# A change to a kernel

A Trainium2 kernel in raw Bass. Each change is traced through the code before it is run; then its result is given, and at the end why.

## The inputs

From the reference program:

~~~python
D_MODEL = 1024
BATCH = 1
SEQ = 2048
DEPTH = 1
DEC_BATCH = 8
DEC_SEQ = 8
PAST_LEN = 4096
PAGE_SIZE = 128
GLA_HEADS = 8
GLA_DK = 32
GLA_DV = 64
GLA_LOW_RANK = 16
GLA_GATE_NORM = 16.0
GLA_CHUNK = 64
SWA_HEADS = 8
SWA_KV_HEADS = 2
SWA_DIM = 64
WINDOW = 128
SWA_BLOCK = 128
MIX_WIDTH = GLA_HEADS * GLA_DV + SWA_HEADS * SWA_DIM
D_FF = -(-8 * D_MODEL // (3 * 256)) * 256
PLE_DIM = 256
EPS = 1e-6
IN_SPLITS = (GLA_HEADS * GLA_DK, GLA_HEADS * GLA_DK, GLA_HEADS * GLA_DV, GLA_HEADS * GLA_DV,
             GLA_LOW_RANK, SWA_HEADS * SWA_DIM, SWA_KV_HEADS * SWA_DIM, SWA_KV_HEADS * SWA_DIM)
D_IN = sum(IN_SPLITS)
kernel_name = "hymba_gla_swa_sink_alibi_decode_step"
_drawn_inputs = setup_inputs
def setup_inputs(seed: int = 0) -> dict:
    key = jax.random.key(seed)
    ks = jax.random.split(key, 24)
    f32 = jnp.float32
    def nrm(k, shape, scale):
        return jax.random.normal(k, shape, f32) * scale
    def gain(k, n):
        return 1.0 + 0.05 * jax.random.normal(k, (DEPTH, n), f32)
    w_buf = min(WINDOW, PAST_LEN)
    return {
        "x_prompt": nrm(ks[0], (BATCH, SEQ, D_MODEL), 1.0),
        "x_sample": nrm(ks[1], (DEC_BATCH, DEC_SEQ, D_MODEL), 1.0),
        "p_prompt": nrm(ks[2], (DEPTH, BATCH, SEQ, PLE_DIM), 1.0),
        "p_sample": nrm(ks[3], (DEPTH, DEC_BATCH, DEC_SEQ, PLE_DIM), 1.0),
        "state_gla": nrm(ks[4], (DEPTH, DEC_BATCH, GLA_HEADS, GLA_DK, GLA_DV), 0.5),
        "cache_swa_k": nrm(ks[5], (DEPTH, DEC_BATCH, w_buf, SWA_KV_HEADS, SWA_DIM), 1.0),
        "cache_swa_v": nrm(ks[6], (DEPTH, DEC_BATCH, w_buf, SWA_KV_HEADS, SWA_DIM), 1.0),
        "w_pre_mix": gain(ks[7], D_MODEL),
        "w_in": nrm(ks[8], (DEPTH, D_MODEL, D_IN), D_MODEL ** -0.5),
        "gla_gate_up": nrm(ks[9], (DEPTH, GLA_LOW_RANK, GLA_HEADS * GLA_DK), GLA_LOW_RANK ** -0.5),
        "gla_gate_b": nrm(ks[10], (DEPTH, GLA_HEADS * GLA_DK), 0.1),
        "gla_norm_w": gain(ks[11], GLA_DV),
        "swa_sinks": nrm(ks[12], (DEPTH, SWA_HEADS), 1.0),
        "w_out": nrm(ks[13], (DEPTH, MIX_WIDTH, D_MODEL), MIX_WIDTH ** -0.5),
        "w_post_mix": gain(ks[14], D_MODEL),
        "w_pre_ffn": gain(ks[15], D_MODEL),
        "w_gate": nrm(ks[16], (DEPTH, D_MODEL, D_FF), D_MODEL ** -0.5),
        "w_up": nrm(ks[17], (DEPTH, D_MODEL, D_FF), D_MODEL ** -0.5),
        "w_down": nrm(ks[18], (DEPTH, D_FF, D_MODEL), D_FF ** -0.5),
        "w_post_ffn": gain(ks[19], D_MODEL),
        "w_ple_gate": nrm(ks[20], (DEPTH, D_MODEL, D_MODEL), D_MODEL ** -0.5),
        "w_ple_proj": nrm(ks[21], (DEPTH, PLE_DIM, D_MODEL), PLE_DIM ** -0.5),
    }
def setup_inputs(seed=0):
    import zlib
    import numpy as np
    out = dict(_drawn_inputs(seed))
    spreads = {}
    factors = {'swa_sinks': 2.744}
    for name, (base, spread) in spreads.items():
        noise = np.random.default_rng([zlib.crc32(name.encode()), seed]).standard_normal(out[name].shape)
        drawn = base * np.exp(spread * noise) if base else spread * noise
        out[name] = __import__('jax').numpy.asarray(drawn.astype(out[name].dtype))
    for name, factor in factors.items():
        out[name] = (out[name] * factor).astype(out[name].dtype)
    return out
~~~

## The kernel

This version passes the check below. Parts that the changes do not touch are left out, as marked.

~~~python
from contextlib import ExitStack
import numpy as np
import concourse.bass as bass
from concourse import mybir
f32 = mybir.dt.float32
f32r = mybir.dt.float32r
u32 = mybir.dt.uint32
ACT = mybir.ActivationFunctionType
ALU = mybir.AluOpType
AX = mybir.AxisListType
P = 128
D_MODEL, SEQ, DEC_BATCH, DEC_SEQ, PLE_DIM, D_FF = 1024, 2048, 8, 8, 256, 2816
HEADS, DK, DV, LOW_RANK, KV_HEADS, SWA_DIM, WINDOW = 8, 32, 64, 16, 2, 64, 128
GATE_NORM, EPS = 16.0, 1e-6
CHUNKS = 4
LR_COLS, LR_SETS = 32, 4
PT = SEQ // CHUNKS
TILES = PT // P
NT = CHUNKS * TILES
DB = 2
NS = DEC_BATCH // DB
DT = DB * DEC_SEQ
# ... lines 23 to 28 left out
SCALE_G = DK ** -0.5
# ... lines 30 to 32 left out
LEVELS, DEC_LEVELS = 7, 3
SLOPES = [2.0 ** (-8.0 * (h + 1) / HEADS) for h in range(HEADS)]
ZQ, ZK, ZV, ZSQ, ZSK, ZSV, ZG, ZN = 0, 2, 4, 8, 12, 13, 14, 16
# ... lines 36 to 145 left out
SLOT, BEFORE, COUNT = [], [], []
# ... lines 147 to 200 left out
def tile_steps(kind, c, first, stride, tiles, gap=14):
    last = 0
    for i, t in enumerate(tiles):
        n = 16 if t < NT else 10
        off = gap * min(i, TILES) + 8 * max(0, i - TILES)
        for s in range(n):
            last = first + int((off + s) * stride)
            beside(kind, c, last, "tile", t, s)
    return last
# ... lines 210 to 298 left out
        self.sem, self.a, self.b = sem, a, b
    def at(self, t, k):
        return (t * self.a if t <= NT else NT * self.a + (t - NT) * self.b) + k
def level_index(t, l):
    return t * LEVELS + l if t < NT else NT * LEVELS + (t - NT) * DEC_LEVELS + l
def build(nc, A, O):
    ctx = ExitStack()
    with ctx:
        def sb(name, shape, dt=f32):
            return ctx.enter_context(nc.sbuf_tensor(name, shape, dt))
        def sem(name):
            return ctx.enter_context(nc.semaphore(name))
# ... lines 311 to 317 left out
        ident = sb("ident", [P, P])
        head_mask = sb("head_mask", [P, 4])
        pair_mask = sb("pair_mask", [P, 2])
        lev_mask = sb("lev_mask", [P, LEVELS, P // 2], u32)
# ... lines 322 to 331 left out
        S = sb("S", [P, 2, 4 * DV])
        Sd = sb("Sd", [P, DB, 2, 4 * DV])
        Sc = sb("Sc", [P, 2, DV])
        Sdc = sb("Sdc", [P, DB, 2, DV])
# ... lines 336 to 399 left out
        eg, ke, qe = r("eg", [P, 2, P]), r("ke", [P, 2, P]), r("qe", [P, 2, P])
# ... lines 401 to 406 left out
        sc = r("sc", [P, 2, 4, 2, P])
        pt = [sc[:, hf, :, :, :].rearrange("p m g k -> p (m g k)").rearrange("p (g n) -> p g n", g=2)
              for hf in range(2)]
        scd = put("R", sc_at, "scd", [P, P + DT])
        ptd = put("R", sc_at + 1024, "ptd", [P, 2 * P])
        ktok2 = put("R", sc_at + 4096, "ktok2", [P, DB, 2 * P])
# ... lines 413 to 420 left out
        ps = ctx.enter_context(nc.psum_tensor("ps", [P, 8, 512], f32))
# ... lines 422 to 429 left out
        def acc(g, c):
            return ps[:, 4 + 2 * (g % 2):6 + 2 * (g % 2), 0:HW] if wide(c) else ps[:, 5 + 2 * (g % 2), :]
        def banks(b, c, part=slice(0, P)):
            return ps[part, b:b + 2, 0:HW] if wide(c) else ps[part, b, :]
# ... lines 434 to 461 left out
        def spans(t):
            return [(0, slice(0, P))] if t < NT else \
                [(b, slice(DEC_SEQ * b, DEC_SEQ * b + DEC_SEQ)) for b in range(DB)]
        def split_blocks(ap, l):
            return ap.rearrange("p q (b two s) -> p q b two s", two=2, s=1 << l)
        def rows(g):
            return slice(DV * g, DV * g + DV)
        def score_bank(m, g):
            n = 2 * P * (m % 2)
            return ps[:, 4 + 2 * g, n:n + 2 * P].rearrange("p (h k) -> p h k", h=2)
        def head_mean(part, jj):
# ... lines 473 to 481 stand in the diff
        w_in = [sem(f"w_in{s}") for s in range(2)]
        w_hi, w_lod = sem("w_hi"), sem("w_lod")
        w_out = [sem(f"w_out{s}") for s in range(2)]
        w_parts = [sem(f"w_parts{s}") for s in range(3)]
        gd = sem("group_done")
        ev = [sem(f"evicted{s}") for s in range(2)]
        x_first = [sem(f"x_first{k}") for k in range(KM)]
        x_in = [sem(f"x_in{k}") for k in range(KM)]
        r_in = [sem(f"r_in{k}") for k in range(KM)]
        h_out = [sem(f"h_out{k}") for k in range(KM)]
        z_out = [sem(f"z_out{s}") for s in range(4)]
# ... lines 493 to 505 left out
        L, LD = LEVELS, DEC_LEVELS
        p_diff = Count(sem("p_diff"), 2 * L, 2 * LD)
# ... lines 508 to 516 left out
        v_lev = Count(sem("v_lev"), 3 * L, 3 * LD)
        v_put = Count(sem("v_put"), 2 * L, 2 * LD)
        v_den = Count(sem("v_den"), 2, 2)
        v_um = Count(sem("v_um"), 2, 2 * DB)
        a_q = Count(sem("a_q"), 0, 3)
        a_lev = Count(sem("a_lev"), L, LD)
        a_eg = Count(sem("a_eg"), 3, 1 + 2 * DB)
        a_vt = Count(sem("a_vt"), 1, 1)
        a_sv = Count(sem("a_sv"), 2, 2)
        a_kt = Count(sem("a_kt"), 1, 1)
        a_exp = Count(sem("a_exp"), HEADS + 1, 2)
        a_norm = Count(sem("a_norm"), HEADS, 1)
        a_pt = Count(sem("a_pt"), 4, 2)
# ... lines 530 to 532 left out
        t_lev = Count(sem("t_lev"), L, LD)
# ... lines 534 to 536 left out
        t_u = Count(sem("t_u"), 1, DB)
        t_pt = Count(sem("t_pt"), 2, 1)
# ... lines 539 to 577 left out
        loads = [(head_w[:], A["head_w"]), (ident[:], A["ident"]), (head_mask[:], A["head_mask"]),
# ... lines 579 to 584 left out
        def _(sp):
# ... lines 586 to 660 left out
            def load_state(s):
                sp.dma_start(vdec[:, :, :], A["cache_vr"][:, s * DB * P:(s + 1) * DB * P]
                             .rearrange("p (b n) -> p b n", b=DB)).then_inc(sv_in, 16)
                for hh in range(4):
                    r_ = slice(DK * hh, DK * hh + DK)
                    sp.dma_start(Sd[r_, :, :, DV * hh:DV * hh + DV].rearrange("p b q v -> p (b q) v"),
                                 A["state"][r_, s * DB * 2 * DV:(s + 1) * DB * 2 * DV]
                                 .rearrange("p (b v) -> p b v", v=DV)).then_inc(sv_in, 16)
                sp.dma_start(Sdc[:, :, :, :].rearrange("p b q v -> p (b q v)"),
                             A["state"][:, s * DB * 2 * DV:(s + 1) * DB * 2 * DV]).then_inc(sv_in, 16)
# ... lines 671 to 688 left out
            def tile(t, s):
# ... lines 690 to 699 left out
                if t == NT - 1:
# ... lines 701 to 703 left out
                    if s == 15:
                        sp.wait_ge(v_um.sem, v_um.at(t, 2))
                        sp.dma_start(O["state_p"], Sc[:, :, :]).then_inc(last_out, 16)
                if t >= NT:
# ... lines 708 to 711 left out
                    if s == 9:
                        sp.wait_ge(v_um.sem, v_um.at(t, 2 * DB))
                        sp.dma_start(O["state"][:, j * DB * 2 * DV:(j + 1) * DB * 2 * DV],
# ... lines 715 to 720 left out
            def step(what, *a):
# ... lines 722 to 731 left out
                elif what == "head" and a[2] == 0:
                    c, part, _ = a
                    if part == 0:
                        t = chunk_tiles(c)[-1]
                        sp.wait_ge(t_pv.sem, t_pv.at(t, 1))
                        sp.wait_ge(v_um.sem, v_um.at(t, 2 if t < NT else 2 * DB))
# ... lines 738 to 793 left out
        def _(gp):
# ... lines 795 to 828 left out
            def diagonal(t):
                w = tw(t)
                gp.wait_ge(a_sv.sem, a_sv.at(t, 1))
                if t_o.at(t, 0) > 0:
                    gp.wait_ge(t_o.sem, t_o.at(t, 0))
                TT(A_t[0:w, :, 0:w], ident[0:w, 0:w].rearrange("p (a i) -> p a i", a=1).broadcast_to([w, HEADS, w]),
                   lane(dsb[0:w, :], HEADS).broadcast_to([w, HEADS, w]), ALU.mult).then_inc(p_A.sem, 1)
            def queries(t):
# ... lines 837 to 840 left out
                TT(qe[:, :, 0:w], zs(t, ZQ, ZQ + 2), eg[:, :, 0:w], ALU.mult).then_inc(p_qe.sem, 1)
            def state(t):
                gp.wait_ge(t_o.sem, t_o.at(t, 1))
                gp.wait_ge(v_um.sem, v_um.at(t, 2))
                TT(S[:, :, :].rearrange("p q (h v) -> p q h v", h=4),
                   Sc[:, :, :].rearrange("p q (h v) -> p q h v", h=1).broadcast_to([P, 2, 4, DV]),
                   head_mask[:, :].rearrange("p (a h v) -> p a h v", a=1, v=1).broadcast_to([P, 2, 4, DV]), ALU.mult
# ... lines 848 to 888 left out
        def _(act):
# ... lines 890 to 896 left out
            def split(n):
# ... lines 898 to 903 left out
                A_(wh[s][:], w_raw[s][:], ACT.Copy).then_inc(w_hi, 1)
            def evict(n, i):
# ... lines 906 to 910 left out
                if u.kind == "z":
# ... lines 912 to 914 left out
                    A_(flat(zst[m % 4][:, 0:width(c)], c), acc(g, c), ACT.Copy, scale=scale).then_inc(ev[g % 2], 1)
                elif u.kind == "out":
                    A_(flat(mixO[:, m, 0:width(c)], c), acc(g, c), ACT.Copy).then_inc(ev[g % 2], 1)
# ... lines 918 to 922 left out
                elif u.kind == "dn":
                    if (16 * KM * c if not wide(c) else 0) > 0:
                        act.wait_ge(y_out, 16 * KM * c if not wide(c) else 0)
                    A_(flat(mF(c, m), c), acc(g, c), ACT.Copy).then_inc(ev[g % 2], 1)
                elif u.kind == "proj":
# ... lines 928 to 932 left out
                    A_(flat(dst, c), acc(g, c), ACT.Copy).then_inc(ev[g % 2], 1)
# ... lines 934 to 940 left out
            def late(c, f):
# ... lines 942 to 951 left out
                A_(dst[:, f % 4, :], tb[:, 0:width(c)], ACT.Copy, scale=0.5).then_inc(a_gh, 1)
# ... lines 953 to 986 left out
            def large(name, ks):
                kind, c = name[0], int(name[1])
                hi = split_at(name)[0]
                for k in ks:
# ... lines 991 to 999 left out
                    A_(hi[:, k, :], norm_src(name, k) if kind != "O" else mixO[:, k, 0:width(c)], ACT.Copy
# ... lines 1001 to 1007 left out
            def gate(c, s):
                n = width(c)
                if s == 1:
# ... lines 1011 to 1013 left out
                    A_(flat(ta[:, 0:n], c), banks(2 if wide(c) else 4, c), ACT.Copy
# ... lines 1015 to 1022 left out
            def head(c, part, s):
# ... lines 1024 to 1026 left out
                if s == 1:
                    if part == 0:
                        t = chunk_tiles(c)[-1]
                        act.wait_ge(t_pv.sem, t_pv.at(t, 1))
                        act.wait_ge(v_um.sem, v_um.at(t, 2 if t < NT else 2 * DB))
                        act.wait_ge(a_o.sem, a_o.at(t, 1))
                        act.wait_ge(v_put.sem, v_put.at(t, 2 * (L if t < NT else LD)))
# ... lines 1034 to 1052 left out
            def lev(t, l):
                i, w = level_index(t, l), tw(t)
                act.wait_ge(p_diff.sem, 2 * i + 2)
                A_(e_lev[i % 4][:, :, 0:w], e_lev[i % 4][:, :, 0:w], ACT.Exp, scale=1 / GATE_NORM
                   ).then_inc(a_lev.sem, 1)
            def ends(t):
                w = tw(t)
                act.wait_ge(p_gend.sem, p_gend.at(t, 1 if t < NT else DB))
                if v_um.at(t, 0) > 0:
                    act.wait_ge(v_um.sem, v_um.at(t, 0))
                if p_qe.at(t, 0) > 0:
                    act.wait_ge(p_qe.sem, p_qe.at(t, 0))
                A_(eg[:, :, 0:w], zs(t, ZG, ZG + 2), ACT.Exp, scale=1 / GATE_NORM).then_inc(a_eg.sem, 1)
# ... lines 1066 to 1071 left out
            def diagonal(t):
# ... lines 1073 to 1076 left out
                A_(dsb[0:w, :], ps[0:w, 3, P:P + HEADS], ACT.Copy).then_inc(a_sv.sem, 1)
                if t_pv.at(t, 0) > 0:
                    act.wait_ge(t_pv.sem, t_pv.at(t, 0))
                A_((vsp[t % 2] if t < NT else vdn)[0:w, :], ps[0:w, 3, 0:P], ACT.Copy).then_inc(a_sv.sem, 1)
            def values(t):
                w = tw(t)
                act.wait_ge(t_vt.sem, t_vt.at(t, 1))
                if t_o.at(t, 0) > 0:
                    act.wait_ge(t_o.sem, t_o.at(t, 0))
                A_(vtok[0:w, :], ps[0:w, 2, :], ACT.Copy).then_inc(a_vt.sem, 1)
            def by_token(t):
                w = tw(t)
                act.wait_ge(t_kt.sem, t_kt.at(t, 1))
# ... lines 1090 to 1096 stand in the diff
                    for g in range(2):
                        i = 2 * m + g
                        A_(sc[:, :, m, g, :], sc[:, :, m, g, :], ACT.Exp, bias=st[:, 3, i:i + 1],
                           accum_out=st[:, 5, i:i + 1]).then_inc(a_exp.sem, 1)
                if ms[-1] == 3:
                    A_(st[:, 6, :], st[:, 4, :], ACT.Exp).then_inc(a_exp.sem, 1)
            def normalise(t, ms):
                act.wait_ge(v_den.sem, v_den.at(t, 2))
                for m in ms:
                    for g in range(2):
                        i = 2 * m + g
                        A_(sc[:, :, m, g, :], sc[:, :, m, g, :], ACT.Copy, scale=st[:, 8, i:i + 1]
                           ).then_inc(a_norm.sem, 1)
# ... lines 1110 to 1116 stand in the diff
                A_(mixO[:, 0:4, tokens(t)], ps[:, 0, 0:4 * w].rearrange("p (j i) -> p j i", j=4), ACT.Copy
                   ).then_inc(a_o.sem, 1)
            def out_window(t):
                act.wait_ge(t_pv.sem, t_pv.at(t, 1))
                for b, r_ in spans(t):
                    n = 4 * (r_.stop - r_.start)
                    o = tokens(t).start
                    A_(mixO[:, 4:8, o + r_.start:o + r_.stop],
                       ps[:, 2, n * b:n * b + n].rearrange("p (m i) -> p m i", m=4), ACT.Copy).then_inc(a_pv.sem, 1)
            def prompt_tile(t, s):
                if s == 0:
                    lev(t, 0)
                    lev(t, 1)
                elif s == 2:
                    ends(t)
                    lev(t, 2)
                elif s == 3:
# ... lines 1134 to 1154 stand in the diff
            def sample_tile(t, s):
                j = t - NT
                if s == 0:
                    act.wait_ge(zt_in[0], zt_val(NT))
                    if t_sc.at(t, 0) > 0:
                        act.wait_ge(t_sc.sem, t_sc.at(t, 0))
                    A_(sqd[:, :].rearrange("p (b m i) -> p m b i", b=DB, m=4),
                       zs(t, ZSQ, ZSQ + 4).rearrange("p m (b i) -> p m b i", b=DB), ACT.Copy).then_inc(a_q.sem, 1)
                    act.wait_ge(kd_in, 32 * (j + 1))
                    for g in range(2):
                        A_(kdec[rows(g), :, g, P:P + DT],
                           zs(t, ZSK, ZSK + 1)[rows(g), :, :].broadcast_to([DV, DB, DT]), ACT.Copy
                           ).then_inc(a_q.sem, 1)
                    lev(t, 0)
                    lev(t, 1)
                elif s == 2:
                    diagonal(t)
                    ends(t)
                    lev(t, 2)
                elif s == 3:
                    values(t)
                    act.wait_ge(v_max.sem, v_max.at(t, 4))
                    A_(scd[:], scd[:], ACT.Exp, bias=st_dec[:, 1:2], accum_out=st_dec[:, 3:4]).then_inc(a_exp.sem, 1)
                    A_(st_dec[:, 4:5], st_dec[:, 2:3], ACT.Exp).then_inc(a_exp.sem, 1)
                elif s == 5:
                    by_token(t)
                    act.wait_ge(v_den.sem, v_den.at(t, 2))
                    A_(scd[:], scd[:], ACT.Copy, scale=st_dec[:, 7:8]).then_inc(a_norm.sem, 1)
                elif s == 7:
# ... lines 1184 to 1192 stand in the diff
                    squares(*a)
                elif what == "ln":
                    root(*a)
                elif what == "sp":
                    large(*a)
                elif what == "gate":
                    gate(*a)
                elif what == "head":
                    head(*a)
                elif what == "tile":
                    (prompt_tile if a[0] < NT else sample_tile)(*a)
                elif what == "psplit":
# ... lines 1205 to 1208 left out
                    A_(dst, src, ACT.Copy).then_inc(p_hi, 1)
# ... lines 1210 to 1228 left out
        def _(dve):
# ... lines 1230 to 1383 left out
            def decay(t, l):
                i, w = level_index(t, l), tw(t)
                s, n = 1 << l, tw(t) >> (l + 1)
                e = split_blocks(e_lev[i % 4][:, :, 0:w], l)
                dve.wait_ge(a_lev.sem, i + 1)
                if i >= 4:
                    dve.wait_ge(t_lev.sem, i - 3)
                V.tensor_tensor(kd[i % 4][:, :, 0:w], zs(t, ZK, ZK + 2), e_lev[i % 4][:, :, 0:w], ALU.mult
                                ).then_inc(v_lev.sem, 1)
                if l == 0:
                    dve.wait_ge(v_qm.sem, v_qm.at(t, 2))
                for q in range(2):
                    V.tensor_tensor(
                        qd[i % 4][:, q, :, 0:w // 2].rearrange("p h (b s) -> p h b s", s=s),
                        split_blocks(qm[:, q, :, 0:w], l)[:, :, :, 1, :],
                        e[:, q:q + 1, :, 1, :].broadcast_to([P, 2, n, s]), ALU.mult).then_inc(v_lev.sem, 1)
# ... lines 1400 to 1407 stand in the diff
                    dve.wait_ge(p_A.sem, p_A.at(t, 1))
                for r_ in range(2):
                    V.copy_predicated(
                        split_blocks(A_t[0:w, 4 * r_:4 * r_ + 4, 0:w], l)[:, :, :, 1, :],
                        lev_mask[0:w, l:l + 1, 0:w // 2].rearrange("p h (b s) -> p h b s", s=s)
                        .broadcast_to([w, 4, n, s]),
                        level_bank(r_, l, w).rearrange("p (h b s) -> p h b s", h=4, s=s)).then_inc(v_put.sem, 1)
            def scores(t, rnd):
                dve.wait_ge(t_sc.sem, t_sc.at(t, rnd + 1))
                if rnd == 0:
                    if t_pv.at(t, 0) > 0:
                        dve.wait_ge(t_pv.sem, t_pv.at(t, 0))
                for m in (2 * rnd, 2 * rnd + 1):
                    for g in range(2):
                        V.scalar_tensor_tensor(sc[:, :, m, g, :], dist[:, 0 if t else 1, :, :], -SLOPES[4 * g + m],
                                               score_bank(m, g), ALU.mult, ALU.add).then_inc(v_sc.sem, 1)
            def maxima(t):
                dve.wait_ge(v_sc.sem, v_sc.at(t, 8))
                V.tensor_reduce(st[:, 0, :], sc[:, :, :, :, :].rearrange("p h m g k -> p (m g) h k"), AX.XY, ALU.max
                                ).then_inc(v_max.sem, 1)
                dve.wait_ge(v_max.sem, v_max.at(t, 1))
                V.tensor_tensor(st[:, 2, :], st[:, 0, :], sinks[:], ALU.max).then_inc(v_max.sem, 1)
                dve.wait_ge(v_max.sem, v_max.at(t, 2))
                if a_exp.at(t, 0) > 0:
                    dve.wait_ge(a_exp.sem, a_exp.at(t, 0))
                V.tensor_scalar(st[:, 3, :], st[:, 2, :], -1.0, None, ALU.mult).then_inc(v_max.sem, 1)
                V.tensor_tensor(st[:, 4, :], sinks[:], st[:, 2, :], ALU.subtract).then_inc(v_max.sem, 1)
            def denominators(t):
                s_ = [st[:, i, :] for i in (5, 6, 7, 8)] if t < NT else [st_dec[:, i:i + 1] for i in (3, 4, 6, 7)]
                dve.wait_ge(a_exp.sem, a_exp.at(t, HEADS + 1 if t < NT else 2))
                V.tensor_tensor(s_[2], s_[0], s_[1], ALU.add).then_inc(v_den.sem, 1)
                dve.wait_ge(v_den.sem, v_den.at(t, 1))
                if a_norm.at(t, 0) > 0:
                    dve.wait_ge(a_norm.sem, a_norm.at(t, 0))
                V.reciprocal(s_[3], s_[2]).then_inc(v_den.sem, 1)
# ... lines 1443 to 1456 stand in the diff
                    masked_queries(t)
                elif s == 1:
                    scores(t, 0)
# ... lines 1460 to 1487 stand in the diff
                elif s == 1:
                    decay(t, 0)
                    decay(t, 1)
                elif s == 2:
                    dve.wait_ge(t_sc.sem, t_sc.at(t, 1))
                    if t_pv.at(t, 0) > 0:
                        dve.wait_ge(t_pv.sem, t_pv.at(t, 0))
                    if a_exp.at(t, 0) > 0:
                        dve.wait_ge(a_exp.sem, a_exp.at(t, 0))
                    V.tensor_tensor(scd[:], ps[:, 4, 0:P + DT], bias_dec[:], ALU.add).then_inc(v_sc.sem, 1)
                    dve.wait_ge(v_sc.sem, v_sc.at(t, 1))
                    V.reduce_max(st_dec[:, 0:1], scd[:], AX.X).then_inc(v_max.sem, 1)
                    dve.wait_ge(v_max.sem, v_max.at(t, 1))
                    V.tensor_tensor(st_dec[:, 5:6], st_dec[:, 0:1], sink_dec[:], ALU.max).then_inc(v_max.sem, 1)
                    dve.wait_ge(v_max.sem, v_max.at(t, 2))
                    V.tensor_scalar(st_dec[:, 1:2], st_dec[:, 5:6], -1.0, None, ALU.mult).then_inc(v_max.sem, 1)
                    V.tensor_tensor(st_dec[:, 2:3], sink_dec[:], st_dec[:, 5:6], ALU.subtract).then_inc(v_max.sem, 1)
                elif s == 3:
# ... lines 1506 to 1515 stand in the diff
                if what == "sq":
                    add_squares(*a)
                elif what == "newt":
                    newton(*a)
                elif what == "nm":
                    apply(*a)
                elif what == "sp":
                    small(*a)
                elif what == "gate":
                    gate(*a)
                elif what == "head":
# ... lines 1527 to 1564 left out
        def _(pe):
            MM, TR = nc.tensor.matmul, nc.tensor.transpose
# ... lines 1567 to 1574 left out
            def products(n, g, k, blk, kinds, first, last_):
                u = UNITS[n]
                xh, xl = operand(u)
                for x in kinds:
                    ww, xx = ((wh, xh), (wh, xl), (wl, xh))[x]
                    for hh, r_ in halves(u.c):
                        out = ps[:, 4 + 2 * (g % 2) + hh, 0:HW] if wide(u.c) else ps[:, 5 + 2 * (g % 2), :]
                        mm = MM(out, ww[SLOT[n]][:, blk * P:blk * P + P], xx[:, k, r_],
# ... lines 1583 to 1618 left out
            def dense(n, part):
# ... lines 1620 to 1636 left out
                for b in range(lo_, hi_):
# ... lines 1638 to 1651 left out
                    for x, (ww, xx) in enumerate(((wh, xh), (wh, xl), (wl, xh))):
                        for hh, r_ in halves(u.c):
                            out = ps[:, 4 + 2 * (g % 2) + hh, 0:HW] if wide(u.c) else ps[:, 5 + 2 * (g % 2), :]
                            last = MM(out, ww[SLOT[n]][:, w_], xx[:, kk, r_], start=(j == 0 and x == 0),
                                      stop=(j == len(ks) - 1 and x == 2))
                    if j == len(ks) - 1:
                        last.then_inc(gd, 1)
            def mean(name):
                c = int(name[1])
                pe.wait_ge(v_ss, ss_at(name, KM - 1))
                for hh, r_ in halves(c):
                    last = MM(ps[:, hh, 0:r_.stop - r_.start], mean_w[:], ssq[:, r_], start=True, stop=True)
                last.then_inc(t_mean, 1)
            def gate(c, s):
                if s == 0:
# ... lines 1667 to 1671 left out
                    for hh, r_ in halves(c):
                        for n in range(KM // LR_SETS):
                            for x, part in enumerate((hi, lo)):
                                for j in range(LR_SETS):
                                    k = n * LR_SETS + j
                                    last = MM(ps[LR_COLS * j:LR_COLS * (j + 1), b + hh, 0:r_.stop - r_.start],
                                              w_lr[:, k, :], part[:, k, r_].bitcast(f32), start=(n == 0 and x == 0),
                                              stop=(n == KM // LR_SETS - 1 and x == 1))
                    last.then_inc(t_lr, 1)
                if s in (2, 4):
# ... lines 1682 to 1686 left out
                    for hh, r_ in halves(c):
                        last = MM(ps[:, b + hh, 0:r_.stop - r_.start], gate_up[:, q * P:(q + 1) * P],
                                  ta[:, r_], start=True, stop=True)
                    last.then_inc(t_gate, 1)
            def head(c, part, s):
# ... lines 1692 to 1696 left out
                for j in range(4):
                    pe.wait_ge(h_sq, 2 * i + j // 2 + 1)
                    if part == 0 and j == 0:
                        pe.wait_ge(a_pv.sem, a_pv.at(t, 1 if t < NT else DB))
                    if part == 1 and j == 0:
                        pe.wait_ge(h_newt, 6 * (i - 1) + 4)
                    out = ps[:, j, :] if part == 0 else ps[:, j // 2, (j % 2) * SAMPLE:(j % 2 + 1) * SAMPLE]
                    last = MM(out, head_w[:], hsq[part][:, j, :], start=True, stop=True)
                    if j % 2:
                        last.then_inc(h_mean, 1)
            def level(t, l):
                i, w = level_index(t, l), tw(t)
# ... lines 1709 to 1717 stand in the diff
                for q in range(2):
                    for r_ in range(2):
                        last = MM(level_bank(r_, l, w)[:, q * 2 * rt:(q + 1) * 2 * rt].rearrange("p (h i) -> p h i", h=2),
                                  kd[i % 4][rows(r_), q, 0:w], qd[i % 4][rows(r_), q, :, 0:rt], start=True, stop=True)
                last.then_inc(t_lev.sem, 1)
            def prompt_scores(t, rnd):
                if rnd == 0:
                    if t == 0:
                        pe.wait_ge(consts_in, 16 * len(loads))
                    pe.wait_ge(zt_in[t % 2], zt_val(t))
                    if a_pt.at(t, 0) > 0:
                        pe.wait_ge(a_pt.sem, a_pt.at(t, 0))
# ... lines 1730 to 1732 left out
                        if t // TILES == 0:
                            pe.wait_ge(v_ga, 7)
                else:
                    pe.wait_ge(v_sc.sem, v_sc.at(t, 4))
                for m in (2 * rnd, 2 * rnd + 1):
                    for g in range(2):
                        last = MM(score_bank(m, g), zt[t % 2][rows(g), ZSQ + m, :], kw[t % 2][rows(g), :, :],
                                  start=True, stop=True)
                last.then_inc(t_sc.sem, 1)
            def first_groups(t):
                return (phase_done("z", 3) - 1, phase_done("z", 3) - 2) if t // TILES == 2 else ()
            def diagonal(t):
# ... lines 1745 to 1752 stand in the diff
                    last = MM(ps[0:w, 3, P:P + HEADS].rearrange("p (r q h) -> p q r h", r=2, q=2)[:, q, :, :],
                              qk[:, q, 0:w], head_mask[:].rearrange("p (r h) -> p r h", r=2), start=True, stop=True)
                last.then_inc(t_sv.sem, 1)
            def values(t):
                w = tw(t)
                if a_pv.at(t, 0) > 0:
                    pe.wait_ge(a_pv.sem, a_pv.at(t, 0))
                for j in range(4):
                    last = TR(ps[0:w, 2, j * P:(j + 1) * P], zs(t, ZV + j, ZV + j + 1)[:, 0, :], ident[:])
# ... lines 1762 to 1799 stand in the diff
                    pe.wait_ge(a_o.sem, a_o.at(t, 0))
                if t >= NT:
                    pe.wait_ge(sv_in, 96 * (t - NT + 1))
                for j in range(4):
                    out = ps[:, 0, j * w:(j + 1) * w]
                    q, r_ = j // 2, slice((j % 2) * P, (j % 2) * P + P)
                    for b, sp_ in spans(t):
                        s_ = S[:, q, r_] if t < NT else Sd[:, b, q, r_]
                        MM(out[:, sp_], s_, qe[:, q, sp_], start=(j == 0 and b == 0), stop=False)
                for j in range(4):
                    out = ps[:, 0, j * w:(j + 1) * w]
                    for hh in range(2):
                        hd_ = 2 * j + hh
                        last = MM(out[DV * hh:DV * hh + DV, :], vtok[0:w, hd_ * DV:(hd_ + 1) * DV],
                                  A_t[0:w, head_at(j, hh), 0:w], start=False,
                                  stop=(j == 3))
                last.then_inc(t_o.sem, 1)
            def out_window(t):
                pe.wait_ge(a_pt.sem, a_pt.at(t, 4))
                pe.wait_ge(v_um.sem, v_um.at(t, 2))
                v_ = [vsp[(t - 1) % 2], vsp[t % 2]]
                for hf in range(2):
                    for g in range(2):
                        last = MM(ps[rows(g), 2, :], v_[hf][:, rows(g)], pt[hf][:, g, :], start=(hf == 0),
                                  stop=(hf == 1))
                last.then_inc(t_pv.sem, 1)
            def prompt_tile(t, s):
                if s == 0:
                    prompt_scores(t, 0)
                elif s == 2:
                    diagonal(t)
                    values(t)
                elif s == 3:
# ... lines 1833 to 1851 stand in the diff
                    out_window(t)
            def sample_tile(t, s):
                if s == 1:
                    pe.wait_ge(a_q.sem, a_q.at(t, 3))
                    if a_pt.at(t, 0) > 0:
                        pe.wait_ge(a_pt.sem, a_pt.at(t, 0))
                    for b in range(DB):
                        for g in range(2):
                            i = 32 * (2 * b + g)
                            last = MM(ps[i:i + 32, 4, 0:P + DT], sqd[:, 32 * b:32 * b + 32], kdec[:, b, g, :],
# ... lines 1862 to 1885 stand in the diff
                        for g in range(2):
                            i = 32 * (2 * b + g)
                            MM(out[rows(g), :], vdec[:, b, rows(g)], ptd[:, i:i + 32], start=True, stop=False)
                            last = MM(out[rows(g), :], vdn[0:DT, rows(g)], ptd[0:DT, P + i:P + i + 32], start=False,
                                      stop=True)
                    last.then_inc(t_pv.sem, 1)
            def step(what, *a):
                if what == "mean":
                    mean(*a)
                elif what == "gate":
                    gate(*a)
                elif what == "head":
# ... lines 1898 to 1908 left out
def constants():
    part = np.arange(P)
    head_mask = (part[:, None] // DK == np.arange(4)[None]).astype(np.float32)
    lev = np.zeros((P, LEVELS, P // 2), np.uint32)
    r = np.arange(P // 2)
    for l in range(LEVELS):
        s = 1 << l
        block = r // s
        lev[:, l, :] = (part[:, None] // (2 * s) == block[None]) & (part[:, None] % (2 * s) < s)
# ... lines 1918 to 1933 left out
    return {
        "mean_w": np.full((P, P), 1 / D_MODEL, np.float32),
        "head_w": (part[:, None] // DV == part[None] // DV).astype(np.float32) / DV,
        "ident": np.eye(P, dtype=np.float32),
        "head_mask": head_mask,
        "pair_mask": (part[:, None] // DK % 2 == np.arange(2)[None]).astype(np.float32),
        "lev_mask": lev,
# ... lines 1941 to 1944 left out
def kernel(**inputs):
# ... lines 1946 to 1989 left out
    state = a["state_gla"][0].reshape(NS, DB, 2, 4, DK, DV)
# ... lines 1991 to 1993 left out
    arrays = {
# ... lines 1995 to 2005 left out
        "state": state.transpose(3, 4, 0, 1, 2, 5).reshape(P, NS * DB * 2 * DV),
# ... lines 2007 to 2013 left out
    outputs = {"y": (P, KM * TOTAL), "kv": (P, 2, P + SAMPLE), "state": (P, NS * DB * 2 * DV),
               "state_p": (P, 2, DV), "k_keep": (DEC_BATCH, P - DEC_SEQ, P), "v_keep": (DEC_BATCH, P - DEC_SEQ, P)}
# ... lines 2016 to 2031 left out
    state_s = o["state"].reshape(4, DK, NS, DB, 2, DV).transpose(2, 3, 4, 0, 1, 5)
    state_p = o["state_p"].reshape(4, DK, 2, DV).transpose(2, 0, 1, 3)
    return (y_prompt.reshape(1, SEQ, D_MODEL), y[-1][PT:].reshape(DEC_BATCH, DEC_SEQ, D_MODEL),
            state_p.reshape(1, 1, HEADS, DK, DV), prompt_kv[0], prompt_kv[1],
            state_s.reshape(1, DEC_BATCH, HEADS, DK, DV), sample_kv[0], sample_kv[1])
~~~

## The check

Each version is built for the chip and then run in the instruction-level simulator with its race detector on. The run must end, and the outputs must be finite and agree with the reference within bounds. A version can fail by a data race, a semaphore race, a deadlock, NaN or inf, wrong values, a read of memory that it has not written, or a refusal by the build. The simulator fills memory that was never written with NaN and refuses most reads of bytes that still belong to an earlier tile.

## Change 1, to the kernel above

~~~diff
--- before.py
+++ after.py
@@ -473,9 +473,15 @@
             return ps[:, jj, 0:2 * SAMPLE].rearrange("p (a n) -> p a n", a=2) if part else ps[:, 2 * jj:2 * jj + 2, :]
         def level_bank(r_, l, w):
             b = r_ + 2 if l == LEVELS - 1 else r_
-            return ps[0:w, b, 256 * (l % 2):256 * (l % 2) + 2 * w]
+            n = 256 * (l % 2) if w == P else 2 * w * l
+            return ps[0:w, b, n:n + 2 * w]
         def head_at(j, hh):
             return 4 * (j % 2) + 2 * (j // 2) + hh
+        def key_bank(hf, g):
+            return ps[:, g, :] if hf else ps[:, 4 + 2 * g, :]
+        def update_at(t, b, q):
+            n = 2 * DV * b + DV * q
+            return ps[:, 2 if t < NT else 6, n:n + DV]
         def lane(ap, n):
             return ap.rearrange("p (n a) -> p n a", a=1)
         first_in, consts_in, consts_set = sem("first_in"), sem("consts_in"), sem("consts_set")
@@ -1090,7 +1096,7 @@
                 if t < NT:
                     A_(ktok[:], ps[:, 3, 0:2 * P], ACT.Copy).then_inc(a_kt.sem, 1)
                 else:
-                    A_(ktok2[0:w, :, :].rearrange("p b n -> p (b n)"), ps[0:w, 3, :], ACT.Copy).then_inc(a_kt.sem, 1)
+                    A_(ktok2[0:w, :, :].rearrange("p b n -> p (b n)"), ps[0:w, 6, :], ACT.Copy).then_inc(a_kt.sem, 1)
             def exps(t, ms):
                 act.wait_ge(v_max.sem, v_max.at(t, 4))
                 for m in ms:
@@ -1110,7 +1116,7 @@
             def by_key(t, hf):
                 act.wait_ge(t_pt.sem, t_pt.at(t, hf + 1))
                 for g in range(2):
-                    A_(pt[hf][:, g, :], ps[:, 4 + 2 * g, :], ACT.Copy).then_inc(a_pt.sem, 1)
+                    A_(pt[hf][:, g, :], key_bank(hf, g), ACT.Copy).then_inc(a_pt.sem, 1)
             def out_gla(t):
                 w = tw(t)
                 act.wait_ge(t_o.sem, t_o.at(t, 1))
@@ -1134,21 +1140,21 @@
                     diagonal(t)
                     values(t)
                     lev(t, 3)
-                elif s == 5:
-                    by_token(t)
-                    exps(t, (0, 1))
                 elif s == 6:
                     lev(t, 4)
                     lev(t, 5)
+                    exps(t, (0, 1))
+                elif s == 7:
+                    by_token(t)
+                    lev(t, 6)
                     exps(t, (2, 3))
-                elif s == 7:
-                    lev(t, 6)
-                elif s == 8:
+                elif s == 9:
                     normalise(t, (0, 1))
-                elif s == 9:
+                elif s == 10:
                     normalise(t, (2, 3))
-                elif s in (11, 13):
-                    by_key(t, (s - 11) // 2)
+                elif s == 13:
+                    by_key(t, 0)
+                    by_key(t, 1)
                 elif s == 15:
                     out_gla(t)
                     out_window(t)
@@ -1184,9 +1190,8 @@
                     act.wait_ge(t_pt.sem, t_pt.at(t, 1))
                     A_(ptd[:, 0:P], ps[:, 4, 0:P], ACT.Copy).then_inc(a_pt.sem, 1)
                     A_(ptd[0:DT, P:2 * P], ps[0:DT, 4, P:2 * P], ACT.Copy).then_inc(a_pt.sem, 1)
-                elif s == 8:
+                elif s == 9:
                     out_gla(t)
-                elif s == 9:
                     out_window(t)
             def step(what, *a):
                 if what == "sq":
@@ -1400,8 +1405,7 @@
             def put_level(t, l):
                 i, w = level_index(t, l), tw(t)
                 s, n = 1 << l, tw(t) >> (l + 1)
-                levels = LEVELS if t < NT else DEC_LEVELS
-                dve.wait_ge(t_lev.sem, i + (2 if l % 2 == 0 and l + 1 < levels else 1))
+                dve.wait_ge(t_lev.sem, i + (DEC_LEVELS - l if t >= NT else 2 if l % 2 == 0 and l + 1 < LEVELS else 1))
                 if l:
                     dve.wait_ge(v_put.sem, 2 * i)
                 else:
@@ -1443,14 +1447,14 @@
             def update(t):
                 dve.wait_ge(a_eg.sem, a_eg.at(t, 1))
                 for b, r_ in spans(t):
-                    dve.wait_ge(t_u.sem, t_u.at(t, b + 1))
+                    dve.wait_ge(t_u.sem, t_u.at(t, 1 if t < NT else DB))
                     if t < NT and p_s.at(t, 0) > 0:
                         dve.wait_ge(p_s.sem, p_s.at(t, 0))
                     if t >= NT:
                         dve.wait_ge(sv_in, 96 * (t - NT + 1))
                     for q in range(2):
                         s_ = Sc[:, q, :] if t < NT else Sdc[:, b, q, :]
-                        V.scalar_tensor_tensor(s_, s_, eg[:, q, r_.stop - 1:r_.stop], ps[:, 2 + b, q * DV:(q + 1) * DV],
+                        V.scalar_tensor_tensor(s_, s_, eg[:, q, r_.stop - 1:r_.stop], update_at(t, b, q),
                                                ALU.mult, ALU.add).then_inc(v_um.sem, 1)
             def prompt_tile(t, s):
                 if s == 0:
@@ -1460,28 +1464,30 @@
                     decay(t, 0)
                 elif s == 2:
                     decay(t, 1)
+                elif s == 3:
+                    decay(t, 2)
                 elif s == 4:
-                    scores(t, 1)
-                    maxima(t)
-                    decay(t, 2)
-                elif s == 5:
                     put_level(t, 0)
                     put_level(t, 1)
                     decay(t, 3)
+                    scores(t, 1)
+                elif s == 5:
+                    maxima(t)
                 elif s == 7:
-                    denominators(t)
-                    update(t)
                     put_level(t, 2)
                     put_level(t, 3)
+                    decay(t, 4)
                 elif s == 8:
-                    decay(t, 4)
                     decay(t, 5)
                     decay(t, 6)
+                    denominators(t)
                 elif s == 10:
                     put_level(t, 4)
                     put_level(t, 5)
                 elif s == 11:
                     put_level(t, 6)
+                elif s == 13:
+                    update(t)
             def sample_tile(t, s):
                 if s == 0:
                     masked_queries(t)
@@ -1506,10 +1512,9 @@
                     decay(t, 2)
                 elif s == 4:
                     denominators(t)
-                    put_level(t, 0)
-                    put_level(t, 1)
-                elif s == 6:
-                    put_level(t, 2)
+                elif s == 5:
+                    for l in range(LD):
+                        put_level(t, l)
                 elif s == 7:
                     update(t)
             def step(what, *a):
@@ -1709,9 +1714,9 @@
                 rt = w // 2
                 pe.wait_ge(v_lev.sem, 3 * i + 3)
                 if l == LEVELS - 1:
-                    pe.wait_ge(v_um.sem, v_um.at(t, 2))
+                    pe.wait_ge(a_vt.sem, a_vt.at(t, 1))
                     pe.wait_ge(a_kt.sem, a_kt.at(t, 1))
-                elif l % 2 == 0 and i:
+                elif i and (l % 2 == 0 if t < NT else l == 0):
                     pe.wait_ge(v_put.sem, 2 * i)
                 if l == 0 and t:
                     pe.wait_ge(a_o.sem, a_o.at(t, 0))
@@ -1745,8 +1750,6 @@
                 w = tw(t)
                 if a_kt.at(t, 0) > 0:
                     pe.wait_ge(a_kt.sem, a_kt.at(t, 0))
-                if t > NT:
-                    pe.wait_ge(v_um.sem, v_um.at(t, 0))
                 TR(ps[0:w, 3, 0:P], zs(t, ZSV, ZSV + 1)[:, 0, :], ident[:])
                 pe.wait_ge(p_qk.sem, p_qk.at(t, 1))
                 for q in range(2):
@@ -1762,38 +1765,43 @@
                 last.then_inc(t_vt.sem, 1)
             def by_token(t):
                 pe.wait_ge(p_ke.sem, p_ke.at(t, 1 if t < NT else DB))
-                pe.wait_ge(a_sv.sem, a_sv.at(t, 2))
                 w = tw(t)
+                if t < NT:
+                    pe.wait_ge(a_sv.sem, a_sv.at(t, 2))
+                elif t > NT:
+                    pe.wait_ge(v_um.sem, v_um.at(t, 0))
                 for b, _ in spans(t):
                     for q in range(2):
-                        last = TR(ps[0:w, 3, (2 * b + q) * P:(2 * b + q + 1) * P],
+                        last = TR(ps[0:w, 3 if t < NT else 6, (2 * b + q) * P:(2 * b + q + 1) * P],
                                   ke[:, q, :] if t < NT else ke2[:, b, q, :], ident[:])
                 last.then_inc(t_kt.sem, 1)
             def update(t):
                 pe.wait_ge(a_kt.sem, a_kt.at(t, 1))
                 pe.wait_ge(a_vt.sem, a_vt.at(t, 1))
+                if t < NT:
+                    pe.wait_ge(v_put.sem, v_put.at(t, 2 * L))
                 w = tw(t)
                 for b, _ in spans(t):
                     for q in range(2):
                         for hh in range(4):
                             at, k_ = q * P + DK * hh, 4 * q + hh
                             lhs = ktok[:, at:at + DK] if t < NT else ktok2[0:w, b, at:at + DK]
-                            last = MM(ps[DK * hh:DK * hh + DK, 2 + b, q * DV:(q + 1) * DV], lhs,
+                            last = MM(update_at(t, b, q)[DK * hh:DK * hh + DK, :], lhs,
                                       vtok[0:w, k_ * DV:(k_ + 1) * DV], start=True, stop=True)
                     last.then_inc(t_u.sem, 1)
             def by_key(t, hf):
                 if hf == 0:
                     pe.wait_ge(a_norm.sem, a_norm.at(t, HEADS))
-                else:
-                    pe.wait_ge(a_pt.sem, a_pt.at(t, 2))
                 for g in range(2):
                     for m in range(4):
-                        last = TR(ps[:, 4 + 2 * g, m * P:(m + 1) * P], sc[:, hf, m, g, :], ident[:])
+                        last = TR(key_bank(hf, g)[:, m * P:(m + 1) * P], sc[:, hf, m, g, :], ident[:])
                 last.then_inc(t_pt.sem, 1)
             def out_gla(t):
                 w = tw(t)
                 pe.wait_ge(v_put.sem, v_put.at(t, 2 * (L if t < NT else LD)))
                 pe.wait_ge(p_qe.sem, p_qe.at(t, 1))
+                if t < NT:
+                    pe.wait_ge(a_pt.sem, a_pt.at(t, 4))
                 if t < NT and p_s.at(t, 0) > 0:
                     pe.wait_ge(p_s.sem, p_s.at(t, 0))
                 if a_o.at(t, 0) > 0:
@@ -1833,19 +1841,17 @@
                     prompt_scores(t, 1)
                     level(t, 0)
                     level(t, 1)
-                elif s == 4:
+                elif s == 6:
                     by_token(t)
-                elif s == 6:
-                    update(t)
                     level(t, 2)
                     level(t, 3)
                 elif s == 9:
                     level(t, 4)
                     level(t, 5)
                     level(t, 6)
-                elif s == 10:
+                elif s == 12:
+                    update(t)
                     by_key(t, 0)
-                elif s == 12:
                     by_key(t, 1)
                 elif s == 14:
                     out_gla(t)
@@ -1862,24 +1868,18 @@
                                       start=True, stop=True)
                     last.then_inc(t_sc.sem, 1)
                     diagonal(t)
-                elif s == 2:
                     values(t)
-                elif s == 3:
-                    level(t, 0)
-                    level(t, 1)
                 elif s == 4:
+                    for l in range(LD):
+                        level(t, l)
                     by_token(t)
-                elif s == 5:
-                    level(t, 2)
                 elif s == 6:
                     update(t)
                     pe.wait_ge(a_norm.sem, a_norm.at(t, 1))
                     TR(ps[:, 4, 0:P], scd[:, 0:P], ident[:])
                     TR(ps[0:DT, 4, P:2 * P], scd[:, P:P + DT], ident[:]).then_inc(t_pt.sem, 1)
-                elif s == 7:
+                elif s == 8:
                     out_gla(t)
-                elif s == 8:
-                    pe.wait_ge(v_um.sem, v_um.at(t, 2 * DB))
                     pe.wait_ge(a_pt.sem, a_pt.at(t, 2))
                     for b in range(DB):
                         out = ps[:, 2, 32 * b:32 * b + 32]
~~~

### Trace

1. Hunks in order.
- `level_bank`: samples (w = 16) use column offset `2 * w * l` instead of a two-way toggle. `key_bank` and `update_at` are new.
- ACT `by_token`: sample keys are read from bank 6 instead of 3. ACT `by_key` reads through `key_bank` (hf 1: banks 0 and 1).
- ACT step tables: exps, lev 6, normalise and by_key move; sample out_gla moves to s 9.
- DVE `put_level`: new wait value. DVE `update`: new t_u target and bank. DVE step tables move.
- PE `level`: l = 6 waits a_vt instead of v_um; samples wait v_put only at l = 0.
- PE `diagonal` loses the v_um wait. `by_token` waits differ per kind. `update` gains v_put for prompts.
- PE `by_key` loses the a_pt wait, `out_gla` gains a_pt, and sample out_window loses v_um. PE step tables move.

2. Sample level columns. With w = 16, l = 0, 1, 2 give columns 0:32, 32:64 and 64:96 of banks 0 and 1, so they are disjoint. Could PE write one while DVE reads another in the same bank? `put_level` waits `i + (DEC_LEVELS - l)`. For base B and l = 0, 1, 2 that is B+3 each time, so all three levels have completed. Level 0 of the next sample waits `v_put >= 2*i`, meaning every earlier put. Closed. For w = 128 the offset is still 0 or 256. Level 2 waits for four puts of its tile and put 2 waits for levels 2 and 3. Put 6 waits for i+1, since level 6 has no partner.

3. Banks 0 and 1 for `by_key`'s hf = 1 half. Are the level products out of them? PE runs `update` first at s 12, and it waits `v_put.at(t, 2 * L)`, i.e. 14 puts. Both `by_key` calls follow on the same queue, so all reads of banks 0 and 1 are over. Then `out_gla` writes bank 0 and waits `a_pt.at(t, 4)`, after all four copies. Level 0 of the next tile waits `a_o.at(t, 0)`, which follows t_o and hence a_pt 4, so bank 1 is free as well.

4. The dropped `a_pt.at(t, 2)` in `by_key(1)`. Its destination no longer shares banks 4 and 6 with hf 0. Its source is sc[:,1], while ACT writes pt[0] over sc[:,0] only after t_pt 1, when those transposes have ended. pt[1] over sc[:,1] waits t_pt 2. Closed. Banks 4 and 6 take hf 0 after a_norm 8, which follows v_den, a_exp and v_sc 8, so the score reads are over.

5. Bank 2 in a prompt tile. The order is values, level 6, update, out_window.
- Level 6 waits a_vt, so ACT has read the values.
- Update waits v_put 14, so put 6 has read bank 2.
- out_window waits `v_um.at(t, 2)`, so DVE has read both updates.
- The next `values` waits a_pv.

Each handover has its wait.

6. Bank 3 in a prompt tile: diagonal, keys, level 6, next diagonal. `by_token` still waits a_sv 2; level 6 waits a_kt. The next diagonal waits only a_kt of the last tile, but PE has already passed update's v_put 14, so put 6 is done.

7. Bank 6 for samples. At t = 16 its last prompt user is key_bank(0,1), read by ACT. PE sample s 1 waits `a_pt.at(t, 0)` before `by_token` at s 4. Update then overwrites columns 0:256 after a_kt. DVE waits t_u = 2 (DB) for both b, so PE is not still writing b = 1 while DVE reads b = 0. The next sample's `by_token` waits v_um of the last. Offsets are 0, 64, 128 and 192, which fits. Narrow dense work uses banks 5 and 7. Wide work uses 4 to 7, but bank 4 is a sample's too, and head 3 waits v_um of the last sample. Scheduling lines that would show more are left out.

8. Removed wait: sample `by_token` no longer waits a_sv 2. Who orders the vdn copy before out_window reads it? No printed wait names that count. PE update waits `a_kt.at(t, 1)` and out_window waits `a_pt.at(t, 2)`. Both are increments of later ACT instructions: diagonal at s 2 precedes by_token at s 5 and the ptd copies at s 7. The Trainium skill's PSUM page calls ScalarE's queue strict FIFO, and engine-attached increments fire on completion. Taken together, a later ACT increment stands after the vdn copy, so the copy is ordered provided completion follows that FIFO; this is the weakest link. The next diagonal's overwrite of bank 3 after a_kt rests on the same order.

9. Sample bank 2. The v_um wait of out_window is gone, since update moved to bank 6. The remaining earlier reader of bank 2 is ACT's vtok copy, and PE update has waited a_vt. Bank 2 is safe, and the next values waits a_pv.

10. Buffer reuse with later steps. ktok is rewritten by ACT after t_kt of the next tile, whose transposes follow update on PE; the skill's TensorE page says matmuls complete in program order. vtok is rewritten only after t_o. eg is rewritten by `ends` only after `v_um.at(t, 0)`. Sc is written after p_s of the last tile, and Pool's state waits v_um 2.

11. Prompt deadlock trace.
- PE s 3 needs decays 0 and 1 (DVE s 1, 2) and v_sc 4 (s 1).
- DVE s 4 puts need levels 0 and 1; decay 3 needs lev 3 (ACT s 3).
- PE s 6 needs puts 0 and 1, and decays 2 and 3.
- ACT s 6 exps need maxima at DVE s 5, which need scores from s 4.
- DVE s 7 needs levels 2 and 3, then lev 4 from ACT s 6. Decay 6 waits t_lev i-3, i.e. level 2, and lev 6, which ACT issues at s 7 ahead of exps(2,3).
- Denominators at s 8 follow ACT s 7; normalise at 9 and 10 follows.
- PE s 9 needs puts 2 and 3 and decays to 6; DVE s 10 and 11 follow; PE s 12, then ACT s 13 and DVE s 13, then PE s 14.

No edge points backward. Pool's step table is left out.

12. Overlap. With gap 14, s 14 and 15 of t share slots with s 0 and 1 of t+1. PE prompt_scores(t+1,0) needs a_pt of t, issued by ACT at s 13. For samples the gap is 8: PE t+1 s 1 now runs `values`, needing a_pv of t from ACT t s 9, which needs PE t s 8, earlier on PE. ACT t+1 s 0, ahead of that, needs loads, p_diff and an old t_sc. It does not need PE t+1 s 1.

13. Sample trace. DVE s 3 decay 2, PE s 4 levels, DVE s 5 puts, PE s 6 update (a_kt from ACT s 5, which needs v_den from DVE s 4), DVE s 7, PE s 8, ACT s 9. It runs forward throughout. decay 2 waits t_lev i-3, which lies in an earlier tile, so issuing all three levels late is legal.

14. Flags and operands. Each update, level and transpose is a self-contained write. The first matmul of out_gla clears bank 0 over all 128 partitions, so bits left by `by_key`'s transposes do not matter. `update_at(...)[DK*hh:...]` starts at 0, 32, 64 or 96 in one bank, with K from partition 0. ACT and DVE read these banks as fp32, which is legal.

15. Weighing: every moved bank has a wait at each handover, and the step order runs forward. The riskiest new access is `by_key`'s transposes into banks 0 and 1, closed by `pe.wait_ge(v_put.sem, v_put.at(t, 2 * L))` in update and `a_pt.at(t, 4)` in out_gla. The vdn read resting on ACT order is the remaining doubt, along with unseen schedule lines. The forecast is a pass.

Verdict before the run: it passes the check (chance of passing: 82 in 100).

### Result

The version passed the check. It also gave the right result on a Trainium2 chip.

## Why change 1 passed

A near version failed with a data race:

~~~text
PsumBankConflict: PSUM bank conflict (core 0): Activation READ(ps) and the earlier PE WRITE(ps) both use PSUM bank 0, partitions 0-31, and nothing orders them: the earlier instruction is PE instruction #639 and engine Activation is only synchronized with PE instructions through #623.
Prior Instruction I-12321 :  PE Matmult out=[dt.float32@ps_set+384:[[4096, 128], [1, 128]]] in=[dt.float32@qe_105_set+128:[[256, 128], [1, 128]], dt.float32@S_set+384:[[512, 128], [1, 128]]] start_tensor_calc=False stop_tensor_calc=False tile_size=(128, 128) tile_position=(0, 0) 
[cut]
~~~

From that version to this one:

~~~diff
--- before.py
+++ after.py
@@ -1801,4 +1801,6 @@
                 pe.wait_ge(v_put.sem, v_put.at(t, 2 * (L if t < NT else LD)))
                 pe.wait_ge(p_qe.sem, p_qe.at(t, 1))
+                if t < NT:
+                    pe.wait_ge(a_pt.sem, a_pt.at(t, 4))
                 if t < NT and p_s.at(t, 0) > 0:
                     pe.wait_ge(p_s.sem, p_s.at(t, 0))
~~~

The change sends the second half of `by_key`'s transposes to banks 0 and 1: `key_bank(1, 0)` is `ps[:, 0, :]`, which `out_gla` also writes. PE orders its own writes, but ACT reads that bank in `A_(pt[hf][:, g, :], key_bank(hf, g), ACT.Copy)`. In `out_gla` the waits on v_put, p_qe, p_s and the previous tile's a_o do not cover this read. The added `pe.wait_ge(a_pt.sem, a_pt.at(t, 4))` does: four increments are two copies for each half.

The near version lacks only that wait. Its message names a PE write with S and qe operands at ps+384, `out_gla`'s j = 3 product in bank 0, unordered with an ACT read. ACT is synchronized through #623, the write is #639. The read's line is cut; it is likely the copy of `key_bank(1, 0)`. The a_pt 4 wait in `out_window` comes too late, after `out_gla`. In the kernel before the change both halves used banks 4 and 6, so bank 0 had no such reader.

The rule is in the message, and the PSUM page agrees: two engines must not use one bank and quadrant unordered. Earlier DVE reads of banks 0 and 1 are closed by `pe.wait_ge(v_put.sem, v_put.at(t, 2 * L))` in `update`, issued before `by_key`.

The trace in hindsight. The forecast was right. Step 3 decided it: it found bank 0 shared by `by_key` and `out_gla`, and named the a_pt 4 wait whose absence fails the near version.

Step 1 is false in listing lev 6 among the ACT steps that move: it stays at s 7, now ahead of `exps(t, (2, 3))`, while the prompt's by_token, which the list omits, moves from s 5 to s 7.

Step 13 is false in "a_kt from ACT s 5, which needs v_den": `by_token(t)` stands before the v_den wait in that ACT step, so a_kt does not need v_den. The a_norm increment after it does; the order still runs forward.

The passing run settles for the simulator step 8's doubt over the vdn copy. Steps 7 and 12 rested partly on left-out scheduling lines, and step 11 left Pool's step table open; the run found no fault there.

To carry over. When a transposed block moves to a PSUM bank that a later accumulation writes, check that a wait which PE issues no later than the accumulation covers the last copy out of the bank; the same wait in a function issued after it is too late.
